# A change to a kernel

A Trainium2 kernel in Tile for eight cores. Each change is traced through the code before it is run; then its result is given, and at the end why.

## The inputs

From the reference program:

~~~python
D_MODEL = 1024
BATCH = 1
SEQ = 2048
DEPTH = 1
MIX_WIDTH = D_MODEL
CONV_WIDTH = MIX_WIDTH // 2
CONV_GROUPS = 8
CONV_K = 3
RET_WIDTH = MIX_WIDTH - CONV_WIDTH
RET_HEADS = 4
RET_HEAD_DIM = RET_WIDTH // RET_HEADS
RET_CHUNK = 128
ROPE_BASE = 10000.0
N_IN_COLS = 3 * CONV_WIDTH + 4 * RET_WIDTH
D_FF = -(-8 * D_MODEL // (3 * 256)) * 256
DN_ALPHA = float((2 * DEPTH) ** 0.25)
DN_BETA = float((8 * DEPTH) ** -0.25)
LN_EPS = 1e-5
N_MOD = 6
kernel_name = "hybrid_shortconv_retention_deepnorm_adaln"
_first_inputs = setup_float32
_narrow_inputs = setup_float32
~~~

The reference program's inputs, by name, type and shape, before any split over the cores:

~~~text
x: bfloat16 [1, 2048, 1024]
c: bfloat16 [1, 1024]
ada_w: bfloat16 [1, 1024, 6144]
ada_b: bfloat16 [1, 6144]
w_in: bfloat16 [1, 1024, 3584]
conv_w: bfloat16 [1, 3, 512]
w_out: bfloat16 [1, 1024, 1024]
ln1_g: bfloat16 [1, 1024]
ln1_b: bfloat16 [1, 1024]
w_gate: bfloat16 [1, 1024, 2816]
w_up: bfloat16 [1, 1024, 2816]
w_down: bfloat16 [1, 2816, 1024]
ln2_g: bfloat16 [1, 1024]
ln2_b: bfloat16 [1, 1024]
~~~

## The kernel

This version passes the check below.

~~~python
import numpy as np
import ml_dtypes
import concourse.bass as bass
from concourse.libnrt import PhysicalAddress, logical_to_physical_core_id
from concourse.replica_groups import get_dma_mask_from_physical
from concourse import mybir
D = 1024
S = 2048
NC_ = 8
T = 256
H = 4
FF = 2816
EPS = 1e-5
ALPHA = float(2.0 ** 0.25)
G8 = [list(range(8))]
BF = mybir.dt.bfloat16
F32 = mybir.dt.float32
ACTF = mybir.ActivationFunctionType
ALU = mybir.AluOpType
NCONST = 52
def input_shard_spec():
    return {
        "c": (None, ("core_a", "core_b", "hbm")),
        "ada_w": (None, ("core_a", "core_b", "hbm"), None),
    }
def _tables():
    h = np.arange(H, dtype=np.float64)
    log_g = np.log1p(-(2.0 ** (-5.0 - h)))
    inv = 10000.0 ** (-np.arange(0, 128, 2, dtype=np.float64) / 128)
    ang = np.arange(S, dtype=np.float64)[:, None] * inv[None, :]
    cos, sin = np.cos(ang), np.sin(ang)
    tab = np.zeros((NC_, 128, NCONST), np.float32)
    rot = np.zeros((NC_, 128, 512), np.float64)
    j = np.arange(128)
    kz = np.exp(-log_g[None, :] * (j[:, None] + 1)) * 128.0 ** -0.5
    eq = EPS * np.exp(-2 * log_g[None, :] * (j[:, None] + 1))
    gl = np.exp(log_g * 128)
    for r in range(NC_):
        t = tab[r]
        cs = cos[r * T:(r + 1) * T].reshape(2, 128, 64)
        sn = sin[r * T:(r + 1) * T].reshape(2, 128, 64)
        rot[r] = np.concatenate([cs, cs, -sn, sn], axis=-1).transpose(1, 0, 2).reshape(128, 512)
        w = np.zeros((8, H))
        for s in range(r):
            w[s] = gl * gl ** (2 * (r - 1 - s))
        t[:, 0:32] = w.reshape(1, 32)
        t[:, 32] = 0.0 if r == 0 else 1.0
        t[:, 33] = -0.5
        t[:, 34:38] = kz
        t[:, 38:42] = kz * gl
        t[:, 42:46] = eq
        t[:, 46:50] = gl[None, :]
    return tab, rot.astype(ml_dtypes.bfloat16)
def _route(arm, src, dst):
    base = arm.logical - arm.logical % 8
    node = arm.node_id_4
    ps = logical_to_physical_core_id(base + src, node, trn_type="TRN2")
    pd = logical_to_physical_core_id(base + dst, node, trn_type="TRN2")
    pa = PhysicalAddress.from_phys(pd, node_id=node)
    return pa, get_dma_mask_from_physical(ps, pd)
def kernel(tc, ins, outs):
    nc = tc.nc
    out = outs[0]
    tab_np, rot_np = _tables()
    tab_d = nc.inline_tensor(tab_np, name="ktab")
    rot_d = nc.inline_tensor(rot_np, name="krot")
    SYNC = mybir.DependencyInfo(mybir.DependencyClass.Sync, mybir.DependencyReason.DATA)
    def after(a, b):
        tc.add_manual_dep(a.ins, b.ins.name, SYNC, reason="order")
    sp, act, dve, pool, pe = nc.sync, nc.scalar, nc.vector, nc.gpsimd, nc.tensor
    pid = nc.partition_id()
    with tc.sbuf_pool(name="cst", bufs=1) as cp, tc.sbuf_pool(name="wbig", bufs=1) as wb, \
            tc.psum_pool(name="ps", bufs=1) as pp:
        mxc = tc.sbuf_pool(name="mx", bufs=1)
        mx = mxc.__enter__()
        wk = mx
        def big(name):
            return wb.tile([128, 4096], BF, name=name, tag="wbig", bufs=14)
        def mm(name="mm"):
            return pp.tile([128, 512], F32, name=name, tag="mm", bufs=6)
        def tp(shape, dt=BF, name="tp"):
            return pp.tile(shape, dt, name=name, tag="tp", bufs=2)
        ET = mybir.EngineType
        order = tc.manual_schedule(engines={ET.PE, ET.DVE, ET.Activation, ET.SP, ET.Pool})
        order.__enter__()
        warm = mx.tile([128, 512], BF, name="warm")
        one = mx.tile([1, 128], BF, name="one")
        ada1 = mx.tile([128, 2048], BF, name="ada1", tag="ada1")
        ccol = cp.tile([128, 1], BF, name="ccol")
        misc = cp.tile([48, 128], BF, name="misc")
        misc2 = cp.tile([28, 128], BF, name="misc2")
        cb = cp.tile([128, 352], BF, name="cb")
        tab = cp.tile([128, NCONST], F32, name="tab")
        rot = mx.tile([128, 2, 2, 128], BF, name="rot")
        xt = cp.tile([128, 2, D], BF, name="xt")
        xh = mx.tile([2, D], BF, name="xh")
        ident = cb[:, 0:128]
        e8 = cb[0:48, 128:176]
        e1 = cb[0:1, 176:224]
        causal = cb[:, 224:352]
        w_in = ins["w_in"][0].rearrange("(k p) n -> p k n", p=128)
        gcols = {"cg": 0, "xin": 512, "bg": 1024, "q": 1536, "k": 2048, "v": 2560, "g": 3072}
        kc = gcols["k"]
        win = {}
        win["k"] = big("w_k")[:].rearrange("p (k n) -> p k n", k=8)
        dve.memset(warm[:], 0.0)
        dve.memset(one[:], 1.0)
        dve.memset(ident, 0.0)
        dve.memset(causal, 1.0)
        pool.affine_select(out=ident, in_=ident, pattern=[[-1, 128]], compare_op=ALU.not_equal, fill=1.0, base=0, channel_multiplier=1)
        pool.affine_select(out=causal, in_=causal, pattern=[[1, 128]], compare_op=ALU.is_ge, fill=0.0, base=0, channel_multiplier=-1)
        dve.memset(e1, 0.0)
        for o in (8, 32):
            dve.memset(e1[:, o:o + 8], 0.125)
        dve.tensor_scalar(e8, ident[0:48, 0:48], 0.125, None, ALU.mult)
        ada_w = ins["ada_w"][0]
        x2 = ins["x"][0]
        sc = cp.tile([128, 1], BF, name="sc")
        junk = cp.tile([128, 1], BF, name="junk")
        act.dma_start(out=ccol[:], in_=ins["c"].rearrange("a p -> p a"))
        act.dma_start(out=misc[:], in_=ins["ada_b"][0].rearrange("(b p) -> b p", p=128))
        act.dma_start(out=win["k"][:, 0:1, :], in_=w_in[:, 0:1, kc:kc + 512])
        for hf in range(2):
            sp.dma_start(out=ada1[:, hf * 1024:(hf + 1) * 1024], in_=ada_w[:, hf * 1024:(hf + 1) * 1024])
        for c in range(2):
            sp.dma_start(out=xt[:, c, :], in_=x2[bass.ds(pid * T + c * 128, 128), :])
        act.activation(junk[:], warm[:, 0:1], ACTF.Silu)
        sp.dma_start(out=win["k"][:, 1:2, :], in_=w_in[:, 1:2, kc:kc + 512])
        act.activation(sc[:], ccol[:], ACTF.Silu)
        chain = []
        def wload(tile_ap, src, gate=None, back=2):
            i = sp.dma_start(out=tile_ap, in_=src)
            if len(chain) >= back:
                after(i, chain[-back])
            if gate is not None:
                after(i, gate)
            chain.append(i)
            return i
        def load_win(n, gate=None, back=2):
            win[n] = big("w_" + n)[:].rearrange("p (k n) -> p k n", k=8)
            return wload(win[n], w_in[:, :, gcols[n]:gcols[n] + 512], gate=gate, back=back)
        def spin(n):
            p = mm("spin")
            for _ in range(n):
                pe.matmul(p[:], warm[:, 0:128], warm[:], start=True, stop=True)
        spin(7)
        ps_mod = pp.tile([128, 48], F32, name="ps_mod", tag="mm", bufs=6)
        mp = cp.tile([128, 48], F32, name="mp")
        def mod_cols(p, lo, hi, src):
            for b in range(lo, hi):
                pe.matmul(p[:, b:b + 1], src[:, (b - lo) * 128:(b - lo + 1) * 128], sc[:], start=(b == lo), stop=False)
            pe.matmul(p[:, lo:hi], misc[:], e8[:, lo:hi], start=False, stop=False)
            last = pe.matmul(p[:, lo:hi], one[:], e1[:, lo:hi], start=False, stop=True)
            return last, dve.tensor_copy(mp[:, lo:hi], p[:, lo:hi])
        mcopy = mod_cols(ps_mod, 0, 16, ada1)
        mg1 = cp.tile([128, 8, 16], F32, name="mg1")
        mg2 = cp.tile([128, 8, 32], F32, name="mg2")
        sg_all = big("sg_all")[:].rearrange("p (r n) -> p r n", r=8)
        ccx = tc.collective(replica_groups=G8, shared_outs=[mg1[:], mg2[:], sg_all], sems=3, stream="mod")
        cc = ccx.__enter__()
        i = cc.remote_dma_broadcast_einops(mg1[:], mp[:, 0:16], remote_sem=cc.sems[0], repeat="R p f -> S p R f")
        cc.wait_inc(cc.sems[0], i, acquire=[mg1[:]])
        for kb in (2, 4, 6):
            wload(win["k"][:, kb:kb + 2, :], w_in[:, kb:kb + 2, kc:kc + 512], gate=mcopy[0], back=3)
        win["v"] = big("w_v")[:].rearrange("p (k n) -> p k n", k=8)
        vc = gcols["v"]
        wload(win["v"][:, 0:4, :], w_in[:, 0:4, vc:vc + 512], back=4)
        sp.dma_start(out=rot[:], in_=rot_d[bass.ds(pid, 1), :, :].rearrange("a p (c s d) -> p (a c) s d", c=2, s=2))
        sp.dma_start(out=tab[:], in_=tab_d[bass.ds(pid, 1), :, :].rearrange("a p n -> p (a n)"))
        wload(win["v"][:, 4:8, :], w_in[:, 4:8, vc:vc + 512], back=4)
        win["q"] = big("w_q")[:].rearrange("p (k n) -> p k n", k=8)
        qc = gcols["q"]
        for kb in (0, 4):
            wload(win["q"][:, kb:kb + 4, :], w_in[:, kb:kb + 4, qc:qc + 512], back=3)
        load_win("g", back=3)
        sp.dma_start(out=xh[:], in_=x2.rearrange("(a b) d -> a b d", b=2)[bass.ds((pid * (T // 2) + (S // 2 - 1)) & (S // 2 - 1), 1), :, :].rearrange("a b d -> (a b) d"))
        sp.dma_start(out=misc2[0:8, :], in_=ins["ln1_g"][0].rearrange("(b p) -> b p", p=128))
        sp.dma_start(out=misc2[8:16, :], in_=ins["ln1_b"][0].rearrange("(b p) -> b p", p=128))
        sp.dma_start(out=misc2[16:28, :], in_=ins["conv_w"][0].rearrange("k (b p) -> (k b) p", p=128))
        load_win("cg")
        spin(2)
        ps_x = [tp([128, 4, 256], name="ps_x") for _ in range(2)]
        for c in range(2):
            for kb in range(8):
                pe.transpose(ps_x[kb // 4][:, kb % 4, c * 128:(c + 1) * 128], xt[:, c, kb * 128:(kb + 1) * 128], ident)
        mod = cp.tile([128, 48], F32, name="mod")
        dve.tensor_reduce(mod[:, 0:16], mg1[:].rearrange("p r b -> p b r"), axis=mybir.AxisListType.X, op=ALU.add)
        hT = mx.tile([128, 8, 258], BF, name="hT")
        for kb in range(8):
            src = ps_x[kb // 4][:, kb % 4, :]
            if kb < 4:
                dve.tensor_scalar(hT[:, kb, 2:258], src, mod[:, 8 + kb:9 + kb], mod[:, kb:kb + 1], ALU.mult, ALU.add)
            else:
                act.activation(hT[:, kb, 2:258], src, ACTF.Identity, bias=mod[:, kb:kb + 1], scale=mod[:, 8 + kb:9 + kb])
        def zgroup(n, c):
            p = mm("z" + n)
            for kb in range(8):
                pe.matmul(p[:], hT[:, kb, 2 + c * 128:2 + (c + 1) * 128], win[n][:, kb, :], start=(kb == 0), stop=(kb == 7))
            return p
        def zcopy(p):
            zb = wk.tile([128, H, 2, 64], BF, name="zb", tag="zb", bufs=3)
            act.copy(zb[:].rearrange("p h a d -> p (h a d)"), p[:])
            return zb
        def rotary(zb, c, name):
            a = wk.tile([128, H, 2, 64], BF, name="ra", tag="ra", bufs=2)
            b = wk.tile([128, H, 2, 64], BF, name="rb", tag="rb", bufs=2)
            o = wk.tile([128, H, 128], BF, name=name, tag=name, bufs=1)
            C4 = rot[:, c, 0, :].unsqueeze(1).to_broadcast([128, H, 128]).rearrange("p h (a d) -> p h a d", a=2)
            S4 = rot[:, c, 1, :].unsqueeze(1).to_broadcast([128, H, 128]).rearrange("p h (a d) -> p h a d", a=2)
            dve.tensor_mul(a[:], zb[:], C4)
            dve.tensor_mul(b[:, :, 0, :], zb[:, :, 1, :], S4[:, :, 0, :])
            dve.tensor_mul(b[:, :, 1, :], zb[:, :, 0, :], S4[:, :, 1, :])
            dve.tensor_add(o[:].rearrange("p h d -> p (h d)"), a[:].rearrange("p h a d -> p (h a d)"), b[:].rearrange("p h a d -> p (h a d)"))
            return o
        kr, qr, sg = [], [], []
        pk2 = [mm("zk0"), mm("zk1")]
        for lo in (0, 2, 4, 6):
            for c in range(2):
                for kb in range(lo, lo + 2):
                    pe.matmul(pk2[c][:], hT[:, kb, 2 + c * 128:2 + (c + 1) * 128], win["k"][:, kb, :], start=(kb == 0), stop=(kb == 7))
        zk = [zcopy(pk2[c]) for c in range(2)]
        for c in range(2):
            kr.append(rotary(zk[c], c, f"kr{c}"))
        vg0 = wk.tile([128, 512], BF, name="vg0")
        vb = [wk.tile([128, 512], BF, name=f"v{c}") for c in range(2)]
        pv2 = [mm("zv0"), mm("zv1")]
        for lo in (0, 4):
            for c in range(2):
                for kb in range(lo, lo + 4):
                    pe.matmul(pv2[c][:], hT[:, kb, 2 + c * 128:2 + (c + 1) * 128], win["v"][:, kb, :], start=(kb == 0), stop=(kb == 7))
        for (t, c, o) in ((vg0, 0, 38), (vb[1], 1, 34)):
            for h in range(H):
                hs = slice(h * 128, (h + 1) * 128)
                act.activation(t[:, hs], pv2[c][:, hs], ACTF.Copy, scale=tab[:, o + h:o + h + 1])
        zq = [zcopy(zgroup("q", 0))]
        pa_, pb_ = mm("kv0"), mm("kv1")
        for (p, c, v) in ((pa_, 0, vg0), (pb_, 1, vb[1])):
            for h in range(H):
                hs = slice(h * 128, (h + 1) * 128)
                pe.matmul(p[:, hs], kr[c][:, h, :], v[:, hs], start=True, stop=True)
        st = mx.tile([128, 512], BF, name="st")
        gk0 = mx.tile([128, 512], F32, name="gk0")
        dve.tensor_copy(gk0[:], pa_[:])
        st_i = dve.tensor_add(st[:], pb_[:], gk0[:])
        load_win("xin", gate=st_i)
        ada2 = big("ada2")
        wload(ada2[:], ada_w[:, 2048:6144])
        load_win("bg")
        wo2 = [big(f"wo{q}")[:].rearrange("p (k n) -> p k n", k=4) for q in range(2)]
        wo = [wo2[q][:, k, :] for q in range(2) for k in range(4)]
        w_out = ins["w_out"][0].rearrange("(k p) n -> p k n", p=128)
        i = cc.remote_dma_broadcast_einops(sg_all, st[:], remote_sem=cc.sems[2], repeat="R p f -> S p R f")
        cc.wait_inc(cc.sems[2], i, acquire=[sg_all])
        for h in range(H):
            hs = slice(h * 128, (h + 1) * 128)
            act.activation(vb[0][:, hs], pv2[0][:, hs], ACTF.Copy, scale=tab[:, 34 + h:35 + h])
        qr.append(rotary(zq[0], 0, "qr0"))
        qr.append(rotary(zcopy(zgroup("q", 1)), 1, "qr1"))
        ps_m = pp.tile([128, 28], BF, name="ps_m", tag="tp", bufs=2)
        pe.transpose(ps_m[:], misc2[:], ident[0:28, 0:28])
        ps_h = pp.tile([128, 8, 2], BF, name="ps_h", tag="tp", bufs=2)
        for kb in range(8):
            pe.transpose(ps_h[:, kb, :], xh[:, kb * 128:(kb + 1) * 128], ident[0:2, 0:2])
        col = cp.tile([128, 28], F32, name="col")
        dve.tensor_copy(col[:], ps_m[:])
        hh = mx.tile([128, 8, 2], F32, name="hh")
        dve.tensor_mul(hh[:], ps_h[:], mod[:, 8:16].unsqueeze(2).to_broadcast([128, 8, 2]))
        dve.tensor_add(hh[:], hh[:], mod[:, 0:8].unsqueeze(2).to_broadcast([128, 8, 2]))
        dve.tensor_scalar(hT[:, :, 0:2], hh[:], tab[:, 32:33], None, ALU.mult)
        def zg(c):
            p = zgroup("g", c)
            s = wk.tile([128, 512], BF, name=f"sg{c}")
            act.activation(s[:], p[:], ACTF.Silu)
            sg.append(s)
        sT, qT, kTs = [], [], []
        def qk_transposes(c):
            pk = tp([128, 512], name="pkT")
            pq = tp([128, 512], name="pqT")
            for h in range(H):
                pe.transpose(pk[:, h * 128:(h + 1) * 128], kr[c][:, h, :], ident)
            for h in range(H):
                pe.transpose(pq[:, h * 128:(h + 1) * 128], qr[c][:, h, :], ident)
            kT = wk.tile([128, 512], BF, name=f"kT{c}")
            q_ = wk.tile([128, 512], BF, name=f"qT{c}")
            act.copy(kT[:], pk[:])
            act.copy(q_[:], pq[:])
            kTs.append(kT)
            qT.append(q_)
        def scores(c):
            p = mm("sc")
            for h in range(H):
                hs = slice(h * 128, (h + 1) * 128)
                pe.matmul(p[:, hs], kTs[c][:, hs], qT[c][:, hs], start=True, stop=True)
            s = wk.tile([128, H, 128], BF, name=f"sT{c}")
            dve.tensor_mul(s[:], p[:].rearrange("p (h d) -> p h d", h=H), causal.unsqueeze(1).to_broadcast([128, H, 128]))
            sT.append(s)
        pr = big("pr")[:].rearrange("p (r n) -> p r n", r=8)
        s_in = [wk.tile([128, 512], BF, name=f"s_in{c}") for c in range(2)]
        wst = tab[:, 0:28].rearrange("p (r h) -> p r h", h=H)
        def decay(eng, r):
            eng.tensor_mul(pr[:, r, :].rearrange("p (h d) -> p h d", h=H), sg_all[:, r, :].rearrange("p (h d) -> p h d", h=H), wst[:, r, :].unsqueeze(2).to_broadcast([128, H, 128]))
        zg(0)
        qk_transposes(0)
        zg(1)
        for r in (4, 5, 6):
            decay(pool, r)
        pool.tensor_add(pr[:, 4, :], pr[:, 4, :], pr[:, 5, :])
        pool.tensor_add(pr[:, 4, :], pr[:, 4, :], pr[:, 6, :])
        for r in (0, 1, 2):
            decay(dve, r)
        scores(0)
        qk_transposes(1)
        yT = mx.tile([128, 8, T], BF, name="yT")
        def zconv(n, b):
            p = mm("cv")
            for kb in range(8):
                pe.matmul(p[:, 0:258], win[n][:, kb, b * 128:(b + 1) * 128], hT[:, kb, :], start=(kb == 0), stop=(kb == 7))
            return p
        cgs, us = [], []
        def conv_cg(b):
            p = zconv("cg", b)
            t = wk.tile([128, 258], BF, name=f"cgs{b}")
            act.copy(t[:], p[:, 0:258])
            cgs.append(t)
        def conv_u(b):
            p = zconv("xin", b)
            u = wk.tile([128, 258], BF, name="u", tag="u", bufs=2)
            dve.tensor_mul(u[:], p[:, 0:258], cgs[b][:])
            y0 = wk.tile([128, T], BF, name="y0", tag="y0", bufs=4)
            y1 = wk.tile([128, T], BF, name="y1", tag="y1", bufs=2)
            y2 = wk.tile([128, T], BF, name="y2", tag="y2", bufs=2)
            act.activation(y0[:], u[:, 0:256], ACTF.Copy, scale=col[:, 16 + b:17 + b])
            act.activation(y1[:], u[:, 1:257], ACTF.Copy, scale=col[:, 20 + b:21 + b])
            act.activation(y2[:], u[:, 2:258], ACTF.Copy, scale=col[:, 24 + b:25 + b])
            us.append((u, y0, y1, y2))
        def conv_y(b):
            u, y0, y1, y2 = us[b]
            dve.tensor_add(y0[:], y0[:], y1[:])
            dve.tensor_add(y0[:], y0[:], y2[:])
        def conv_bg(b):
            p = zconv("bg", b)
            dve.tensor_mul(yT[:, b, :], p[:, 2:258], us[b][1][:])
        def rstd_of(var_ap, n, name, eps=None):
            r = cp.tile([128, n], F32, name=name, tag=name, bufs=2)
            if eps is None:
                pool.tensor_scalar(r[:], var_ap, EPS, None, ALU.add)
            else:
                pool.tensor_tensor(r[:], var_ap, eps, ALU.add)
            pool.tensor_tensor(r[:], r[:], tab[:, 33:34].to_broadcast([128, n]), ALU.pow)
            return r
        yrs = {}
        def ret(c):
            p = mm("y")
            for h in range(H):
                hs = slice(h * 128, (h + 1) * 128)
                pe.matmul(p[:, hs], sT[c][:, h, :], vb[c][:, hs], start=True, stop=False)
                pe.matmul(p[:, hs], qT[c][:, hs], s_in[c][:, hs], start=False, stop=True)
            bst = wk.tile([128, H, 6], F32, name="bst", tag="bst", bufs=2)
            mv = wk.tile([128, H, 2], F32, name="mv", tag="mv", bufs=2)
            for h in range(H):
                dve.bn_stats(bst[:, h, :], p[:, h * 128:(h + 1) * 128])
            for h in range(H):
                dve.bn_aggr(mv[:, h, :], bst[:, h, :])
            yrs[c] = [p, mv, rstd_of(mv[:, :, 1], H, "rs", tab[:, 42:46])]
        def ret_n(c):
            p, mv, rs = yrs[c]
            nm = wk.tile([128, H], F32, name="rnm", tag="rnm", bufs=2)
            dve.scalar_tensor_tensor(nm[:], mv[:, :, 0], -1.0, rs[:], ALU.mult, ALU.mult)
            yr = wk.tile([128, H, 128], BF, name="yr", tag="yr", bufs=2)
            for h in range(H):
                act.activation(yr[:, h, :], p[:, h * 128:(h + 1) * 128], ACTF.Identity, bias=nm[:, h:h + 1], scale=rs[:, h:h + 1])
            yrs[c] = yr
        def ret_mul(c):
            yr = yrs[c]
            dve.tensor_mul(yr[:].rearrange("p h d -> p (h d)"), yr[:].rearrange("p h d -> p (h d)"), sg[c][:])
        def ret_T(c):
            pt = tp([128, H, 128], name="pyT")
            for h in range(H):
                pe.transpose(pt[:, h, :], yrs[c][:, h, :], ident)
            act.copy(yT[:, 4:8, c * 128:(c + 1) * 128], pt[:])
        def wo_scale(kb):
            dve.tensor_mul(wo[kb], wo[kb], gm[:])
        decay(dve, 3)
        conv_cg(0)
        scores(1)
        conv_cg(1)
        dve.tensor_add(pr[:, 0:2, :], pr[:, 0:2, :], pr[:, 2:4, :])
        dve.tensor_add(pr[:, 0, :], pr[:, 0, :], pr[:, 1, :])
        conv_cg(2)
        dve.tensor_add(s_in[0][:], pr[:, 0, :], pr[:, 4, :])
        pool.tensor_mul(s_in[1][:].rearrange("p (h d) -> p h d", h=H), s_in[0][:].rearrange("p (h d) -> p h d", h=H), tab[:, 46:50].unsqueeze(2).to_broadcast([128, H, 128]))
        pool.tensor_add(s_in[1][:], s_in[1][:], gk0[:])
        conv_u(0)
        conv_u(1)
        ret(0)
        conv_y(0)
        ps_mod2 = pp.tile([128, 48], F32, name="ps_mod2", tag="mm", bufs=6)
        mcopy2 = mod_cols(ps_mod2, 16, 48, ada2)
        i = cc.remote_dma_broadcast_einops(mg2[:], mp[:, 16:48], remote_sem=cc.sems[1], repeat="R p f -> S p R f")
        cc.wait_inc(cc.sems[1], i, acquire=[mg2[:]])
        ccx.__exit__(None, None, None)
        wload(wo2[0], w_out[:, 0:4, :], gate=mcopy2[1])
        conv_cg(3)
        conv_y(1)
        ret_n(0)
        conv_u(2)
        dve.tensor_reduce(mod[:, 16:48], mg2[:].rearrange("p r b -> p b r"), axis=mybir.AxisListType.X, op=ALU.add)
        modb = cp.tile([128, 32], BF, name="modb")
        dve.tensor_copy(modb[:], mod[:, 16:48])
        ret(1)
        conv_u(3)
        conv_y(2)
        pmT = pp.tile([32, 128], BF, name="pmT", tag="tp", bufs=2)
        pe.transpose(pmT[:], modb[:], ident)
        mT = cp.tile([32, 128], BF, name="mT")
        dve.tensor_copy(mT[:], pmT[:])
        gd = nc.dram_tensor("gd", [4, D], BF)
        gm = mx.tile([128, D], BF, name="gm", tag="ada1")
        gf = cp.tile([128, D], BF, name="gf")
        wload(wo2[1][:, 0:2, :], w_out[:, 4:6, :])
        sp.dma_start(out=gd[:, :].rearrange("a (b p) -> (a b) p", p=128), in_=mT[:])
        wload(wo2[1][:, 2:4, :], w_out[:, 6:8, :])
        sp.dma_start(out=gm[:], in_=gd[0:1, :].to_broadcast([128, D]))
        ret_mul(0)
        ret_n(1)
        conv_y(3)
        conv_bg(0)
        conv_bg(1)
        conv_bg(2)
        ret_mul(1)
        ret_T(0)
        conv_bg(3)
        ret_T(1)
        s2 = cp.tile([128, 8], F32, name="s2")
        b2 = cp.tile([128, 8], F32, name="b2")
        dve.tensor_mul(s2[:], col[:, 0:8], mod[:, 32:40])
        dve.tensor_mul(b2[:], col[:, 8:16], mod[:, 32:40])
        dve.tensor_add(b2[:], b2[:], mod[:, 24:32])
        rows = {}
        for n in ("ln1_g", "ln1_b", "ln2_g", "ln2_b"):
            rows[n] = cp.tile([128, D], BF, name="r_" + n)
        fcols = [(0, 512), (512, 512), (1024, 512), (1536, 512), (2048, 512), (2560, 256)]
        w_g = ins["w_gate"][0].rearrange("(k p) n -> p k n", p=128)
        w_u = ins["w_up"][0].rearrange("(k p) n -> p k n", p=128)
        wg, wu = [], []
        for (o, n) in fcols:
            if o == 1536:
                sp.dma_start(out=gf[:], in_=gd[3:4, :].to_broadcast([128, D]))
                for r in ("ln1_g", "ln1_b"):
                    sp.dma_start(out=rows[r][:], in_=ins[r][0:1, :].to_broadcast([128, D]))
            a = big(f"wg{o}")
            b = big(f"wu{o}") if n == 512 else a
            a = a[:, 0:8 * n].rearrange("p (k n) -> p k n", k=8)
            b = b[:, 4096 - 8 * n:4096].rearrange("p (k n) -> p k n", k=8)
            for q in range(0, n, n // (2 if o == 512 else 1)):
                e = q + n // (2 if o == 512 else 1)
                wload(a[:, :, q:e], w_g[:, :, o + q:o + e])
                wload(b[:, :, q:e], w_u[:, :, o + q:o + e])
            wg.append(a)
            wu.append(b)
        w_d = ins["w_down"][0].rearrange("(k p) n -> p k n", p=128)
        wd = []
        for g in range(6):
            nb = 4 if g < 5 else 2
            av = big(f"wd{g}")[:].rearrange("p (k n) -> p k n", n=D)
            wload(av[:, 0:nb, :], w_d[:, g * 4:g * 4 + nb, :])
            for q in range(nb):
                wd.append(av[:, q, :])
        for r in ("ln2_g", "ln2_b"):
            sp.dma_start(out=rows[r][:], in_=ins[r][0:1, :].to_broadcast([128, D]))
        h2T = cp.tile([128, 8, T], BF, name="h2T")
        def norm_stats(t, name):
            bs = cp.tile([128, 2, 6], F32, name="bs", tag="bs", bufs=2)
            m = cp.tile([128, 2], F32, name="m", tag="m", bufs=2)
            for hf in range(2):
                dve.bn_stats(bs[:, hf, :], t[:, hf * 512:(hf + 1) * 512])
            dve.bn_aggr(m[:], bs[:].rearrange("p a b -> p (a b)"))
            r = rstd_of(m[:, 1:2], 1, "rs1")
            return m, r
        pw = {}
        xcs = {}
        tts, nst = {}, {}
        def norm1_in(c, hf):
            if hf == 0:
                tts[c] = cp.tile([128, D], F32, name="t1", tag="t1", bufs=2)
                nst[c] = cp.tile([128, 2, 6], F32, name="bs", tag="bs", bufs=2)
            t = tts[c]
            hs = slice(hf * 512, (hf + 1) * 512)
            dve.tensor_mul(t[:, hs], pw[c, hf][:], gm[:, hs])
            dve.scalar_tensor_tensor(t[:, hs], xt[:, c, hs], ALPHA, t[:, hs], ALU.mult, ALU.add)
            dve.bn_stats(nst[c][:, hf, :], t[:, hs])
        def norm1_mid(c):
            m = cp.tile([128, 2], F32, name="m", tag="m", bufs=2)
            dve.bn_aggr(m[:], nst[c][:].rearrange("p a b -> p (a b)"))
            r = rstd_of(m[:, 1:2], 1, "rs1")
            xc = cp.tile([128, D], BF, name="xc", tag="xc", bufs=2)
            dve.tensor_scalar(xc[:], tts[c][:], m[:, 0:1], None, ALU.subtract)
            xcs[c] = [xc, None, r]
        def norm1_end(c):
            dgr = cp.tile([128, 128], BF, name="dgr", tag="dgr", bufs=2)
            dve.tensor_scalar(dgr[:], ident, xcs[c][2][:], None, ALU.mult)
            xcs[c][1] = dgr
        def h2_T(c):
            xc, dgr, r = xcs[c]
            pt = [tp([128, 4, 128], F32, name="pxT") for _ in range(2)]
            for kb in (0, 2, 4, 6, 1, 3, 5, 7):
                pe.matmul(pt[kb % 2][:, kb // 2, :], xc[:, kb * 128:(kb + 1) * 128], dgr[:], start=True, stop=True)
            for kb in range(8):
                o = h2T[:, kb, c * 128:(c + 1) * 128]
                s = pt[kb % 2][:, kb // 2, :]
                if kb % 2 == 0 and c == 1:
                    dve.tensor_scalar(o, s, s2[:, kb:kb + 1], b2[:, kb:kb + 1], ALU.mult, ALU.add)
                else:
                    act.activation(o, s, ACTF.Identity, bias=b2[:, kb:kb + 1], scale=s2[:, kb:kb + 1])
        def wout_h(c, hf, ks=(0, 1, 2, 3, 4, 5, 6, 7)):
            if ks[0] == 0:
                pw[c, hf] = mm("wo")
            hs = slice(hf * 512, (hf + 1) * 512)
            for kb in ks:
                pe.matmul(pw[c, hf][:], yT[:, kb, c * 128:(c + 1) * 128], wo[kb][:, hs], start=(kb == 0), stop=(kb == 7))
        wout_h(0, 0)
        norm1_in(0, 0)
        wout_h(0, 1)
        norm1_in(0, 1)
        norm1_mid(0)
        norm1_end(0)
        wout_h(1, 0)
        norm1_in(1, 0)
        wout_h(1, 1, (0, 1, 2, 3, 4, 5))
        h2_T(0)
        wout_h(1, 1, (6, 7))
        norm1_in(1, 1)
        norm1_mid(1)
        norm1_end(1)
        mxc.__exit__(None, None, None)
        ffc = tc.sbuf_pool(name="ff", bufs=1, reuse_waits="tile")
        wk = ffc.__enter__()
        res = [wk.tile([128, D], F32, name=f"res{c}") for c in range(2)]
        aT = wk.tile([128, 22, T], BF, name="aT")
        rhl = wk.tile([128, 2, 128], BF, name="rhl")
        pg = {}
        scaled = set()
        def gate_up(fs, t0, t1, hook=None):
            for f in fs:
                if f not in pg:
                    pg[f] = mm("gu")
            for kb in range(8):
                if kb == 2 and hook is not None:
                    hook()
                for f in fs:
                    g, o = f // 4, (f % 4) * 128
                    for (w, z) in ((wg, 0), (wu, 256)):
                        pe.matmul(pg[f][:, z + t0:z + t1], w[g][:, kb, o:o + 128], h2T[:, kb, t0:t1], start=(kb == 0 and z == 0), stop=(kb == 7 and z > 0))
        def glu(f):
            p = pg[f]
            gs = wk.tile([128, T], BF, name="gs", tag="gs", bufs=3)
            act.activation(gs[:], p[:, 0:256], ACTF.Silu)
            dve.tensor_mul(aT[:, f, :], p[:, 256:512], gs[:])
        NSPLIT = 5
        SCALE = {14: (0, 1, 3), 15: (2,), 16: (4, 5, 7), 17: (6,), 18: (8, 9, 10, 11), 19: (12, 13, 15), 20: (14, 16, 19), 21: (17, 18, 20, 21)}
        gate_up(range(NSPLIT - 1), 0, 128)
        gate_up([NSPLIT - 1], 0, 128, lambda: h2_T(1))
        gate_up(range(NSPLIT), 128, 256)
        for f in range(NSPLIT):
            glu(f)
        for f in range(NSPLIT, 22):
            pg[f] = mm("gu")
            g, o = f // 4, (f % 4) * 128
            for (w, z) in ((wg, 0), (wu, 256)):
                for kb in range(8):
                    pe.matmul(pg[f][:, z:z + 256], w[g][:, kb, o:o + 128], h2T[:, kb, :], start=(kb == 0), stop=(kb == 7))
            glu(f)
            if f in (8, 9):
                c = f - 8
                xc, dgr, r = xcs[c]
                dve.scalar_tensor_tensor(res[c][:], xc[:], r[:], rows["ln1_g"][:], ALU.mult, ALU.mult)
                dve.tensor_add(res[c][:], res[c][:], rows["ln1_b"][:])
                if c:
                    dve.tensor_scalar(rhl[:, 0, :], res[c][:, 896:1024], ALPHA, None, ALU.mult)
                    dve.scalar_tensor_tensor(rhl[:, 1, :], res[c][:, 896:1024], ALPHA, rhl[:, 0, :], ALU.mult, ALU.subtract)
            for k in SCALE.get(f, ()):
                (pool if k % 4 == 3 else dve).tensor_mul(wd[k], wd[k], gf[:])
        eps_t = cp.tile([128, 1], F32, name="eps_t")
        dve.memset(eps_t[:], EPS)
        act.activation(junk[:], eps_t[:], ACTF.Sqrt)
        pid_a = act.partition_id()
        order.__exit__(None, None, None)
        ov = out[0].rearrange("(r c p) d -> c p r d", c=2, p=128)
        for c in range(2):
            order = tc.manual_schedule(engines={ET.DVE, ET.Activation})
            order.__enter__()
            t = cp.tile([128, D], F32, name="t2", tag="t1", bufs=2)
            bs = cp.tile([128, 8, 6], F32, name="bs2", tag="bs2", bufs=2)
            pieces = [(0, 512), (512, 384), (896, 128)] if c else [(0, 512), (512, 512)]
            for (o, n) in pieces:
                p = mm("dn")
                hs = slice(o, o + n)
                for q in range(2 if n == 128 else 0):
                    pe.matmul(p[:, 0:n], ident, rhl[:, q, :], start=(q == 0), stop=False)
                for f in range(22):
                    pe.matmul(p[:, 0:n], aT[:, f, c * 128:(c + 1) * 128], wd[f][:, hs], start=(f == 0 and n > 128), stop=(f == 21))
                if n == 128:
                    dve.bn_stats(bs[:, o // 128, :], p[:, 0:n])
                    act.copy(t[:, hs], p[:, 0:n])
                    continue
                dve.scalar_tensor_tensor(t[:, hs], res[c][:, hs], ALPHA, p[:, 0:n], ALU.mult, ALU.add)
                for q in range(o, o + n, 128):
                    dve.bn_stats(bs[:, q // 128, :], t[:, q:q + 128])
            m = cp.tile([128, 2], F32, name="m", tag="m", bufs=2)
            dve.bn_aggr(m[:], bs[:].rearrange("p a b -> p (a b)"))
            r = cp.tile([128, 1], F32, name="rstd", tag="rstd", bufs=2)
            act.activation(r[:], m[:, 1:2], ACTF.Sqrt, bias=eps_t[:])
            yo = wk.tile([128, D], BF, name="yo", tag="yo", bufs=2)
            og = [big(f"og{c}{hf}")[:].rearrange("p (r n) -> p r n", r=8) for hf in range(2)]
            def slot(o, n):
                return og[o // 512][:, :, o % 512:o % 512 + n]
            def sub_mul(o):
                lo = slice(o, o + 256)
                dve.scalar_tensor_tensor(t[:, lo], t[:, lo], m[:, 0:1], rows["ln2_g"][:, lo], ALU.subtract, ALU.mult)
            def mul_add(o):
                lo = slice(o, o + 256)
                dve.scalar_tensor_tensor(yo[:, lo], t[:, lo], r[:], rows["ln2_b"][:, lo], ALU.mult, ALU.add)
            near = [(0, 256), (256, 256), (512, 512)] if c else [(0, 512), (512, 512)]
            far = [(o, 256) for o in range(0, D, 256)] if c else near
            nm = cp.tile([128, 1], F32, name="nm", tag="nm", bufs=2)
            z = wk.tile([128, 512], BF, name="zn", tag="zn", bufs=2)
            sub_mul(0)
            dve.reciprocal(r[:], r[:])
            mul_add(0)
            dve.scalar_tensor_tensor(nm[:], m[:, 0:1], -1.0, r[:], ALU.mult, ALU.mult)
            for o in (0, 256):
                act.activation(z[:, o:o + 256], t[:, 512 + o:768 + o], ACTF.Identity, bias=nm[:], scale=r[:])
            sub_mul(256)
            mul_add(256)
            for o in (512, 768):
                hs = slice(o, o + 256)
                dve.tensor_mul(z[:, o - 512:o - 256], z[:, o - 512:o - 256], rows["ln2_g"][:, hs])
                dve.tensor_add(yo[:, hs], z[:, o - 512:o - 256], rows["ln2_b"][:, hs])
            order.__exit__(None, None, None)
            with tc.collective(replica_groups=G8, shared_outs=og, sems=len(near) + len(far), stream=f"f{c}") as cc:
                ns, fs_ = cc.sems[:len(near)], cc.sems[len(near):]
                for arm in tc.SwitchCoreId([mybir.EngineType.Pool], n=256):
                    me = arm.logical % 8
                    masks = {q: _route(arm, q, 0)[1] for q in range(1, 8)}
                    close = [q for q in masks if bin(masks[q]).count("1") == 16]
                    assert close == [1, 2, 3]
                    if me:
                        pa, mask = _route(arm, me, 0)
                        for sem, (o, n) in zip(*((ns, near) if me in close else (fs_, far))):
                            cc.remote_dma(slot(o, n)[:, me, :], yo[:, o:o + n], remote_sem=sem, pid=pa.pnc, routing_id=pa.rid, dma_engine_mask=mask)
                    else:
                        cc.wait_entry_barrier(synchronizes=og)
                        for sems, pieces_, rs in ((ns, near, close), (fs_, far, [q for q in masks if q not in close])):
                            n_inc = sum(bin(masks[q]).count("1") for q in rs)
                            for sem, (o, n) in zip(sems, pieces_):
                                cc.wait_inc(sem, n_inc, acquire=[slot(o, n)[:, rs[0]:rs[-1] + 1, :]])
                def own(o, n):
                    sp.dma_start(out=ov[c][:, 0, o:o + n], in_=yo[:, o:o + n], cond=(pid == 0))
                own(0, 512)
                for (o, n) in near:
                    act.dma_start(out=ov[c][:, 1:4, o:o + n], in_=slot(o, n)[:, 1:4, :], cond=(pid_a == 0))
                for (o, n) in far:
                    sp.dma_start(out=ov[c][:, 4:8, o:o + n], in_=slot(o, n)[:, 4:8, :], cond=(pid == 0))
                    if o == 0:
                        own(512, 512)
        ffc.__exit__(None, None, None)
~~~

## The check

Each version is built for the chip and then run in the instruction-level simulator with its race detector on. The run must end, and the outputs must be finite and agree with the reference within bounds. A version can fail by a data race, a semaphore race, a deadlock, NaN or inf, wrong values, a read of memory that it has not written, or a refusal by the build. The simulator fills memory that was never written with NaN and refuses most reads of bytes that still belong to an earlier tile. Tile gives a tile its slot at its first write; tiles of one tag take their slots in the order in which the code first writes them, while other ready work may be reordered; a deadlock over slots is found when the kernel is built.

## Change 1, to the kernel above

~~~diff
--- before.py
+++ after.py
@@ -164,10 +164,10 @@
             wload(win["k"][:, kb:kb + 2, :], w_in[:, kb:kb + 2, kc:kc + 512], gate=mcopy[0], back=3)
         win["v"] = big("w_v")[:].rearrange("p (k n) -> p k n", k=8)
         vc = gcols["v"]
-        wload(win["v"][:, 0:4, :], w_in[:, 0:4, vc:vc + 512], back=4)
+        for lo, hi in ((0, 2), (2, 4), (4, 8)):
+            wload(win["v"][:, lo:hi, :], w_in[:, lo:hi, vc:vc + 512], back=4)
         sp.dma_start(out=rot[:], in_=rot_d[bass.ds(pid, 1), :, :].rearrange("a p (c s d) -> p (a c) s d", c=2, s=2))
         sp.dma_start(out=tab[:], in_=tab_d[bass.ds(pid, 1), :, :].rearrange("a p n -> p (a n)"))
-        wload(win["v"][:, 4:8, :], w_in[:, 4:8, vc:vc + 512], back=4)
         win["q"] = big("w_q")[:].rearrange("p (k n) -> p k n", k=8)
         qc = gcols["q"]
         for kb in (0, 4):
@@ -179,16 +179,16 @@
         sp.dma_start(out=misc2[16:28, :], in_=ins["conv_w"][0].rearrange("k (b p) -> (k b) p", p=128))
         load_win("cg")
         spin(2)
-        ps_x = [tp([128, 4, 256], name="ps_x") for _ in range(2)]
+        ps_x = [tp([128, 2, 256], name="ps_x") if q < 2 else pp.tile([128, 2, 256], BF, name="ps_x", tag="mm", bufs=6) for q in range(4)]
         for c in range(2):
             for kb in range(8):
-                pe.transpose(ps_x[kb // 4][:, kb % 4, c * 128:(c + 1) * 128], xt[:, c, kb * 128:(kb + 1) * 128], ident)
+                pe.transpose(ps_x[kb // 2][:, kb % 2, c * 128:(c + 1) * 128], xt[:, c, kb * 128:(kb + 1) * 128], ident)
         mod = cp.tile([128, 48], F32, name="mod")
         dve.tensor_reduce(mod[:, 0:16], mg1[:].rearrange("p r b -> p b r"), axis=mybir.AxisListType.X, op=ALU.add)
         hT = mx.tile([128, 8, 258], BF, name="hT")
         for kb in range(8):
-            src = ps_x[kb // 4][:, kb % 4, :]
-            if kb < 4:
+            src = ps_x[kb // 2][:, kb % 2, :]
+            if kb not in (1, 4, 7):
                 dve.tensor_scalar(hT[:, kb, 2:258], src, mod[:, 8 + kb:9 + kb], mod[:, kb:kb + 1], ALU.mult, ALU.add)
             else:
                 act.activation(hT[:, kb, 2:258], src, ACTF.Identity, bias=mod[:, kb:kb + 1], scale=mod[:, 8 + kb:9 + kb])
@@ -224,9 +224,9 @@
         vg0 = wk.tile([128, 512], BF, name="vg0")
         vb = [wk.tile([128, 512], BF, name=f"v{c}") for c in range(2)]
         pv2 = [mm("zv0"), mm("zv1")]
-        for lo in (0, 4):
+        for lo, hi in ((0, 2), (2, 4), (4, 8)):
             for c in range(2):
-                for kb in range(lo, lo + 4):
+                for kb in range(lo, hi):
                     pe.matmul(pv2[c][:], hT[:, kb, 2 + c * 128:2 + (c + 1) * 128], win["v"][:, kb, :], start=(kb == 0), stop=(kb == 7))
         for (t, c, o) in ((vg0, 0, 38), (vb[1], 1, 34)):
             for h in range(H):
@@ -343,9 +343,9 @@
         def rstd_of(var_ap, n, name, eps=None):
             r = cp.tile([128, n], F32, name=name, tag=name, bufs=2)
             if eps is None:
-                pool.tensor_scalar(r[:], var_ap, EPS, None, ALU.add)
-            else:
-                pool.tensor_tensor(r[:], var_ap, eps, ALU.add)
+                pool.tensor_scalar(r[:], var_ap, EPS, -0.5, ALU.add, ALU.pow)
+                return r
+            pool.tensor_tensor(r[:], var_ap, eps, ALU.add)
             pool.tensor_tensor(r[:], r[:], tab[:, 33:34].to_broadcast([128, n]), ALU.pow)
             return r
         yrs = {}
~~~

### Trace

1. The hunks, in the diff's order.
   - (a) SP queue: `win["v"]` is loaded in slices 0:2, 2:4, 4:8 with `back=4`, all three ahead of the `rot` and `tab` loads. The old halves are gone.
   - (b) `ps_x` becomes four [128, 2, 256] BF tiles, two of tag `tp` (bufs 2) and two of tag `mm` (bufs 6). The transposes index `kb // 2`, `kb % 2`.
   - (c) The `hT` evacuation reads the new tiles. DVE takes kb 0, 2, 3, 5, 6 and ACT takes 1, 4, 7.
   - (d) The v matmuls run in blocks 0:2, 2:4, 4:8.
   - (e) `rstd_of` with `eps is None` becomes one `pool.tensor_scalar(r[:], var_ap, EPS, -0.5, ALU.add, ALU.pow)`.

2. Hunk (a), coverage. The slices 0:2, 2:4 and 4:8 cover k blocks 0 to 7 once each. Source and destination are both [128, hi-lo, 512]. All are written before the v matmuls in program order, so Tile has a writer for every block.

3. Hunk (a), the chain. Can a manual edge point forward or form a cycle? Before it, `chain` is [k2, k4, k6]. For v0:2 the length is 3, below `back=4`, so no chain edge is made. For v2:4 the length is 4 and `chain[-4]` is k2. For v4:8 the chain is [k2, k4, k6, v0, v2], so `chain[-4]` is k4. The first q load, back 3, sees length 6 and takes v0. The second q load takes v2, `g` takes v4, and `cg` with back 2 takes the second q load. Every target is an earlier SP DMA.
   The only gate there is `mcopy[0]`, a matmul that needs `ada1`, `sc`, `misc` and the constants. `ada1` comes from SP DMAs issued before the k2 load; `ccol` and `misc` come from the ACT queue. Nothing upstream of the gate needs v, `rot` or `tab`, so no cycle forms. `tab` is first read by the v activations and `rot` by `rotary`, both later in the code.

4. Hunk (b), sizes and indices. 2 × 256 × 2 bytes = 1024 bytes per partition, under one 2 KiB bank. The `mm` slots are already 512 × 4 = 2048 bytes, so the pool stays at 6 + 2 = 8 banks. Transpose kb=0 goes to tile 0, row 0; kb=3 to tile 1, row 1; kb=4 to tile 2, row 0; kb=7 to tile 3, row 1. With c in 0, 1 the columns are 0:128 and 128:256. The evacuation uses the same `kb // 2, kb % 2`, so data and index agree. The transposed dtype is BF in and BF out, as the Trainium skill requires for a transpose into PSUM, with unit step and even runs on 4-byte boundaries.

5. Hunk (b), slots. Does taking two `mm` tiles starve a later one? First writes of `mm` in order: spin(7), `ps_mod`, spin(2), ps_x[2] (at kb=4), ps_x[3] (at kb=6), zk0, zk1, zv0, zv1, zq, kv0, kv1.
   - The first six of these fill the six slots, zk0 taking the last.
   - zk1 needs one release: spin(7) has only PE accessors, long before.
   - zv0 can take the slot of `ps_mod`, freed after `dve.tensor_copy(mp[:, lo:hi], ...)`, which precedes the broadcast of mg1.
   - zv1 can take spin(2)'s slot. zq can take ps_x[2]'s, freed after the kb 4 and 5 evacuations; kv0 takes ps_x[3]'s, freed after kb 6 and 7. kv1 takes zk0's, freed after its `zcopy`.
   
   None of these releases depends on a PE instruction behind the waiting one: the evacuations need `mod`, which needs mg1, which needs only `ps_mod`. `pv2[0]` stays live until the later vb[0] activations, holding one slot as it did. `tp` sees ps_x[0], ps_x[1], then `ps_m` and `ps_h`, again after the evacuations. No deadlock over slots.

6. Hunk (b), written bits. Could a transpose in an `mm` bank leave bits that spoil a later sum? The later users zq and kv0 start with `start=True`: zq's first matmul covers all 512 columns, so it overwrites and sets the bits itself. kv0 uses `start=True, stop=True` per head with no accumulation across heads. The stale bits do not reach a result.

7. Hunk (c), bank sharing, the sharp change. Previously DVE read one bank and ACT the other. Now ps_x[0] holds kb 0 (DVE) and kb 1 (ACT), ps_x[2] holds kb 4 (ACT) and kb 5 (DVE), and ps_x[3] holds kb 6 (DVE) and kb 7 (ACT). The Trainium skill on PSUM says that two engines reading one bank and quadrant at once raise a collision, reads against reads included, and these columns being disjoint does not help. Does anything order the pairs?
   The kernel sets no edge of its own. Tile's bank tracker does: it serializes any same-bank pair of two engines within a tensor. Each pair lies inside one tile, so kb 1 waits for kb 0, kb 5 for kb 4, and kb 7 for kb 6. Between different tiles the banks are disjoint because all four are live at once.

8. Do those edges cycle under the manual order? DVE order is 0, 2, 3, 5, 6; ACT order is 1, 4, 7. Edges: 0→1, 4→5, 6→7. ACT runs 1 after 0, then 4; DVE 5 waits for ACT 4, which waits on nothing DVE has queued behind 5. ACT 7 waits for DVE 6. The graph is acyclic; the cost is only time. PE transposes into ps_x[0] for c=1 precede both readers in program order.

9. Hunk (c), values. Both branches compute scale times x plus shift: DVE with `mod[:, 8+kb]` mult then `mod[:, kb]` add, ACT with `Identity`, bias and scale. All eight kb are covered. ACT `Identity` from BF PSUM into BF SBUF was already used for kb 4 and 7. The scalars are fp32 columns of `mod[:, 0:16]`, written by the reduce just before.

10. Hunk (d). Per c, kb runs 0, 1, then 2, 3, then 4 to 7, with `start` at 0 and `stop` at 7. `pv2[0]` and `pv2[1]` are different banks, so interleaving two open groups clears nothing of the other. Sums are the same terms in the same order.

11. Hunk (e), operands. Callers with `eps is None` are `norm1_mid` (and `norm_stats`, never called). `var_ap` is `m[:, 1:2]`, an SBUF tile written by `bn_aggr`; the output `r` is SBUF, so Pool touches no PSUM. Positional order out, in, scalar1, scalar2, op0, op1 matches `dve.tensor_scalar(hT..., ALU.mult, ALU.add)`. The value is (var + 1e-5)^-0.5, equal to the old pair with `tab[:, 33]` = -0.5.
    Is pow legal in Pool's `tensor_scalar`? Pool already executes `ALU.pow` as `tensor_tensor`, and `tensor_scalar` with add; the Trainium skill does not say which ops Pool's two-op form takes. That remains a small build risk.

12. Hunk (e), ordering. The removed second instruction read `r` that Pool had just written; that same-engine dependence disappears with it. `return r` leaves the eps branch for `ret` intact, with its own add and pow. Readers `norm1_end` and the res step follow `r` by Tile's tracking. Tag "rs1" has 2 slots for two calls.

13. Weighing. The loads, indices, slot counts and sums agree. The riskiest new access is ACT reading `ps_x[0][:, 1, :]` beside DVE reading `ps_x[0][:, 0, :]` in one bank; both lines are in one tile, which Tile serializes, in an order without a cycle. The residue is the legality of the fused add and pow on Pool. The forecast is that the version passes.

Verdict before the run: it passes the check (chance of passing: 87 in 100).

### Result

The version was refused by the build.

~~~text
AssertionError: tensor_scalar on nc.gpsimd: op0=add and op1=pow must each be one of bypass, add, subtract, mult, max, min, is_equal, is_gt, is_ge, is_le, is_lt, the Pool engine's TENSOR_SCALAR op set (neuron-cc: NCC_IXCG966 "Instruction engine check failed (Pool)"; a bit-vector op pair is a Vector-engine-only form there, NCC_IBIR766). not_equal and the bit-vector ops run on nc.vector.tensor_scalar; divide, pow, mod and abs_max on neither engine's tensor_scalar
~~~

## Trying a fix

Step 11 named this risk: whether Pool's `tensor_scalar` takes `ALU.pow`. The message settles it: op0=add is in the Pool engine's set, op1=pow is not, and `nc.vector.tensor_scalar` lacks pow too. The fault is the fused line in `rstd_of`; pow must stay in the `tensor_tensor` form used before the change.

~~~diff
--- before.py
+++ after.py
@@ -344,7 +344,7 @@
             r = cp.tile([128, n], F32, name=name, tag=name, bufs=2)
             if eps is None:
-                pool.tensor_scalar(r[:], var_ap, EPS, -0.5, ALU.add, ALU.pow)
-                return r
-            pool.tensor_tensor(r[:], var_ap, eps, ALU.add)
+                pool.tensor_scalar(r[:], var_ap, EPS, None, ALU.add)
+            else:
+                pool.tensor_tensor(r[:], var_ap, eps, ALU.add)
             pool.tensor_tensor(r[:], r[:], tab[:, 33:34].to_broadcast([128, n]), ALU.pow)
             return r
~~~

With the patch `rstd_of` is the function of the passing kernel: a lone add in `tensor_scalar`, then pow as `tensor_tensor` against `tab[:, 33:34]`. It adds no tile and no new access. What remains is whatever the refusal hid in the other hunks: the two `ps_x` tiles in tag `mm`, the banks shared by DVE and ACT, and the v load order. Slots, edges and sums there agree on recount, so a pass is likely. Chance of passing: 88 in 100.

The patched version passed the check.

The run confirms that restoring the separate add and pow removes the refusal, and that the version with the remaining hunks passes together; no hunk was tested alone, and the patched version was not run on a chip. The patch cures the fault. It gives up hunk (e) whole, so the second Pool instruction and its dependence on `r` return. The other hunks stay. The code shows no other place to mend, since the retention branch already uses `tensor_tensor` for both operations.

## Why change 1 failed

The rule comes from the build's op list: each op of a `tensor_scalar` has to be in the set of the engine that runs it, whatever that engine accepts in `tensor_tensor`. Before the change these lines were protected by the split: the scalar form carried the add alone, and the power took its exponent as a tensor, broadcast from `tab[:, 33:34]`.

On a chip. The build refuses this version, so no program exists and nothing reaches a chip.

The trace in hindsight. Step 11 asked the right question, "Is pow legal in Pool's `tensor_scalar`?", then left it as "a small build risk". It leaned on Pool already running `ALU.pow` as `tensor_tensor` and add as `tensor_scalar`, as if the legality of an op in one instruction carried over to another. Step 13 did keep the fused form as the residue, but ranked it below the shared bank of `ps_x[0]`, a hazard that step 7 had already settled.

The printed code gave a warning. The kernel keeps a constant column, `t[:, 33] = -0.5`, only to broadcast it as a tensor for a separate pow, although an immediate would have been shorter; every `tensor_scalar` of the first kernel uses only add, mult or subtract. That makes the fused form doubtful; the certainty comes from the message.

Step 5's count of six first writes of `mm` before zk1 is right. The refused version could not test its finding of no deadlock, but the patched version keeps the same tiles and passed the check. The same run supports step 8, since the patch touches only `rstd_of`. Step 7 rests on Tile serializing accesses by two engines to one bank of a tile.

To carry over. When two instructions are fused into one `tensor_scalar`, check each op against that instruction's own op set on that engine; an op proven on `tensor_tensor` is no evidence, and pow is refused in `tensor_scalar` on both Pool and the Vector engine.
